# A change to a kernel

A Trainium2 kernel in raw Bass. Each change is traced through the code before it is run; then its result is given, and at the end why.

## The inputs

From the reference program:

~~~python
D_MODEL = 1024
BATCH = 1
SEQ = 512
DEPTH = 1
MIX_WIDTH = D_MODEL
ATT_WIDTH = MIX_WIDTH // 2
RWKV_WIDTH = MIX_WIDTH - ATT_WIDTH
HD_ATT = 64
H_ATT = ATT_WIDTH // HD_ATT
HD_RWKV = 64
H_RWKV = RWKV_WIDTH // HD_RWKV
Q_LORA = 256
KV_LATENT = 128
IDX_HEADS = 8
IDX_DIM = 64
TOPK_MAX = 256
Q_BLOCK = 128
NUM_BUCKETS = 32
MAX_DISTANCE = 128
DECAY_LORA = 64
AAA_LORA = 64
GATE_LORA = 160
GN_EPS = 64e-5
ATT_COLS = Q_LORA + KV_LATENT + IDX_DIM + IDX_HEADS
RWKV_COLS = 3 * RWKV_WIDTH + DECAY_LORA + AAA_LORA + GATE_LORA
IN_COLS = ATT_COLS + RWKV_COLS
D_FF = -(-8 * D_MODEL // 768) * 256
NORM_EPS = 1e-6
DEPTH_2 = 2
CHUNK = 64
RMS_EPS = 1e-6
D_FF_2 = 2816
POOL_WINDOWS = (2, 4, 8, 16)
POOL_GROUP = D_MODEL // 8
POOL_WIDTH = POOL_GROUP * len(POOL_WINDOWS)
FOX_HEADS = 8
FOX_HEAD_DIM = D_MODEL // (2 * FOX_HEADS)
FOX_WIDTH = FOX_HEADS * FOX_HEAD_DIM
AB_IN = POOL_WIDTH + 3 * FOX_WIDTH + FOX_HEADS
AB_MIX = POOL_WIDTH + FOX_WIDTH
MLA_HEADS = 16
MLA_V = 64
def setup_inputs(seed=0):
    out = dict(first_inputs(seed))
    for name, value in second_inputs(seed + 1).items():
        if name != "x":
            out[name + "_2"] = value
    return out
def setup_inputs(seed=0):
    import zlib
    import numpy as np
    out = dict(_drawn_inputs(seed))
    spreads = {}
    factors = {'mix_post_norm': 2.98,
     'ffn_post_norm': 3.696,
     'q_norm': 4.289,
     'kv_norm': 4.446,
     'idx_k_norm': 4.831,
     'w_decay_up': 8.0,
     'a0': 3.581,
     'k_k': 8.0,
     'k_a': 3.007,
     'ln_x_gain': 4.314,
     'ln_x_bias': 8.0,
     'mla_q_norm_2': 8.0,
     'mla_kv_norm_2': 8.0}
    for name, (base, spread) in spreads.items():
        noise = np.random.default_rng([zlib.crc32(name.encode()), seed]).standard_normal(out[name].shape)
        drawn = base * np.exp(spread * noise) if base else spread * noise
        out[name] = __import__('jax').numpy.asarray(drawn.astype(out[name].dtype))
    for name, factor in factors.items():
        out[name] = (out[name] * factor).astype(out[name].dtype)
    return out
~~~

## The kernel

This version passes the check below. Parts that the changes do not touch are left out, as marked.

~~~python
import math
from contextlib import ExitStack
import numpy as np
import concourse.bass as bass
from concourse import mybir
F32 = mybir.dt.float32
F32R = mybir.dt.float32r
I32 = mybir.dt.int32
ALU = mybir.AluOpType
ACT = mybir.ActivationFunctionType
AX = mybir.AxisListType
P = 128
T = 512
D = 1024
KD = D // P
F = 2816
KF = F // P
HD = 64
TB = T // P
# ... lines 20 to 46 left out
    at, out = base, {}
# ... lines 48 to 64 left out
    def add(self, name, count, src, marks=2, split=True):
# ... lines 66 to 83 left out
class Core:
    def __init__(self, nc, ctx, io, plan):
        self.nc, self.ctx, self.io, self.plan = nc, ctx, io, plan
        sb = lambda name, shape, dt=F32: ctx.enter_context(nc.sbuf_tensor(name, shape, dt))
# ... lines 88 to 96 left out
        self.bank = [ctx.enter_context(nc.psum_tensor(f"bank{i}", [P, 512], F32)) for i in range(8)]
# ... lines 98 to 102 left out
    def k(self, name):
        a, b = CONST[name]
        return self.const[:, a:b]
# ... lines 106 to 122 left out
class SumOfSquares:
    def __init__(self, K, st, tag, src, dst, bank):
        self.K, self.src, self.dst, self.bank = K, src, dst, bank
        self.s_sq, self.s_add, self.s_sum = st.sems(f"{tag}_squared", f"{tag}_added", f"{tag}_summed")
# ... lines 127 to 138 left out
        K, d = self.K, self.dst
# ... lines 140 to 147 left out
        K = self.K
        K.nc.scalar.activation(K.warm[:, :], K.k("eps")[:, 0:1], ACT.Sqrt)
class Rstd:
    def __init__(self, K, st, tag, bank, out, width, sums=None):
        self.K, self.bank, self.out, self.width, self.sums = K, bank, out, width, sums
        self.col = st.sb(f"{tag}_root", [P, TB])
        self.value = K.bank[out][:, :]
        self.s_root, self.s_inv, self.s_out = st.sems(f"{tag}_root", f"{tag}_inverse", f"{tag}_spread")
    def root(self, act):
        K = self.K
        if self.sums:
            act.wait_ge(self.sums.s_sum, 1)
        K.nc.scalar.activation(self.col[:, :], K.bank[self.bank][:, 0:TB], ACT.Sqrt, bias=K.k("eps")[:, 0:1],
                               scale=1.0 / self.width).then_inc(self.s_root, 1)
# ... lines 162 to 165 left out
        K = self.K
# ... lines 167 to 173 left out
class Split:
    PERIOD = 12
    def __init__(self, K, st, norm=None):
        self.K, self.nc, self.norm = K, K.nc, norm
        if norm:
            self.s_h, = st.sems("normed")
# ... lines 180 to 187 left out
        self.s_hh, self.s_hl, self.s_hl2 = st.sems("feat_high", "feat_low_even", "feat_low_odd")
    def high(self, act, name, r, t=0, words=SLOT):
        K, s = self.K, self.K.plan.segments[name]
# ... lines 191 to 196 left out
        self.nc.scalar.copy(self.wh[:, n % 2, 0:words], K.ring[:, n % RING, 0:words]).then_inc(K.high_done, 1)
    def low(self, dve, name, r, t=0, words=SLOT):
        K, s = self.K, self.K.plan.segments[name]
# ... lines 200 to 203 left out
    def chunk(self, pe, name, r, width, t=0):
        K, s = self.K, self.K.plan.segments[name]
# ... lines 206 to 225 left out
    def features_scalar(self, act):
        K = self.K
        if self.norm:
            for k in range(KD):
                act.wait_ge(self.s_h, k + 1)
                self.nc.scalar.copy(self.hh[:, k, :], K.h[:, k, :]).then_inc(self.s_hh, 1)
    def normed_vector(self, dve):
        K, v = self.K, self.nc.vector
        gain, shift = self.norm
        dve.wait_ge(self.rstd.s_out, 1)
        for k in range(KD):
            ins = v.scalar_tensor_tensor(K.h[:, k, :], K.x[:, k, :], gain(k), self.rstd.value, ALU.mult, ALU.mult)
            if shift:
                dve.drain()
                ins = v.tensor_scalar(K.h[:, k, :], K.h[:, k, :], shift(k), None, ALU.add)
            ins.then_inc(self.s_h, 1)
# ... lines 242 to 261 left out
    def feature(self, pe, k, wait, cols=slice(0, T)):
# ... lines 263 to 266 left out
    last, n = None, 0
# ... lines 268 to 275 left out
        last = pe.matmul(out, al, bh, start=False, stop=stop and cur is None)
# ... lines 277 to 279 left out
        last = pe.matmul(out, a, b, start=start and n == 0, stop=stop and n == len(pairs) - 1)
    return last
def stage(K, name):
    st = ExitStack()
# ... lines 284 to 293 left out
    st.sem = sem
    st.sb = lambda n, shape, dt=F32: st.enter_context(nc.sbuf_tensor(f"{name}_{n}", shape, dt))
    st.sems = lambda *ns: [sem(n) for n in ns]
    return st
def start_stage(K, xin_rows):
    nc, io = K.nc, K.io
    with stage(K, "start") as st:
        rows = st.sb("rows", [P, 2, P])
        xin = st.sb("xin", [P, TB, D])
        s_const, s_x, s_zero, s_turned, s_copied = st.sems("const", "x", "zero", "turned", "copied")
        s_rows, st.n_rows = st.sems("rows_a", "rows_b"), [0, 0]
# ... lines 305 to 313 left out
        with nc.Block() as block:
# ... lines 315 to 328 left out
            def _(dve):
                nc.vector.memset(rows[:, :, :], 0.0).then_inc(s_zero, 1)
# ... lines 331 to 337 left out
            def _(pe):
                pe.wait_ge(s_const, 16)
                pe.wait_ge(s_rows[0], 16 * st.n_rows[0])
                pe.transpose(K.bank[0][:, 0:N_A], rows[0:N_A, 0, :], K.k("ident")[0:N_A, 0:N_A]).then_inc(s_turned, 1)
                pe.wait_ge(s_rows[1], 16 * st.n_rows[1])
                pe.transpose(K.bank[1][:, 0:N_B], rows[0:N_B, 1, :], K.k("ident")[0:N_B, 0:N_B]).then_inc(s_turned, 1)
                pe.wait_ge(s_x, 16 * TB)
# ... lines 345 to 373 left out
class Modulation:
    def __init__(self, K, st, name, first):
        self.K, self.nc, self.name, self.first = K, K.nc, name, first
        self.seg = K.plan.segments[name]
        self.row = st.sb("row", [1, 2, WC])
        self.s_silu, self.s_row, self.s_turned = st.sems("silu_c", "row_out", "row_turned")
# ... lines 380 to 388 left out
        K = self.K
# ... lines 390 to 407 left out
        K = self.K
        self.nc.scalar.activation(K.coef[:, 0:8], K.par[:, COL["c"]:COL["c"] + 8], ACT.Silu).then_inc(self.s_silu, 1)
    def scalar(self, act):
        K = self.K
# ... lines 412 to 416 left out
        K, v, mod, coef = self.K, self.nc.vector, self.K.mod, self.K.coef
# ... lines 418 to 454 left out
        K.sum_bank = nxt.bank
def norm_stage(K, name, jobs, carry=False, loads=None):
    nc = K.nc
    with stage(K, name) as st:
        sq = st.sb("sq", [P, sum(len(job[0]) for job in jobs), T])
        s_w, = st.sems("written")
        sums, rstds, at = [], [], 0
        for j, (tiles, width, _) in enumerate(jobs):
# ... lines 463 to 466 left out
        with nc.Block() as block:
# ... lines 468 to 472 left out
            def _(act):
# ... lines 474 to 478 left out
                if carry:
                    for k in range(KD):
                        act.wait_ge(s_w, k + 1)
# ... lines 482 to 496 left out
            def _(dve):
# ... lines 498 to 501 left out
                for r, (tiles, _, write) in zip(rstds, jobs):
                    dve.wait_ge(r.s_out, 1)
                    for i in range(len(tiles)):
                        write(i, r.value, dve).then_inc(s_w, 1)
# ... lines 506 to 513 left out
    norm_stage(K, name, [(tiles_of(K.h), D, write)], carry=True)
# ... lines 515 to 526 left out
def ffn_stage(K, name, residual, norm):
# ... lines 528 to 530 left out
    with stage(K, name) as st:
        S = Split(K, st, norm)
        ah, al = st.sb("act_hi", [P, 8, T], F32R), st.sb("act_lo", [P, 8, T], F32R)
        g, a = st.sb("silu", [P, 2, T]), st.sb("act", [P, 2, T])
        s_silu, s_act, s_al, s_free = st.sems("silu", "act", "act_low", "out_read")
# ... lines 536 to 659 left out
def linear_stage(K, name, tiles, banks=8, scalar=lambda t: t % 2 == 1, extra=None, src=None, norm=None, carry=False):
# ... lines 661 to 663 left out
    with stage(K, name) as st:
        S = Split(K, st, norm)
        s_v, s_s = st.sems("vector_out", "scalar_out")
        nxt = SumOfSquares(K, st, "next", tiles_of(K.x), tiles_of(K.h), 7) if carry else None
        mine = [scalar(t) for t in range(len(tiles))]
        if "sems" in extra:
            extra["sems"](st)
# ... lines 671 to 677 left out
        with nc.Block() as block:
# ... lines 679 to 698 left out
            def evacuate(e, side, split):
                for n, (seg, j, words, members) in enumerate(chunks):
# ... lines 701 to 703 left out
                    for t in members:
                        if mine[t] == side:
                            e.wait_ge(K.tiles_done, plan.tile(seg, j, tiles[t][2]))
                            shape = tiles[t][5]
                            ins = tiles[t][6](K.bank[t % banks][0:shape[0], 0:shape[1]], "scalar" if side else "vector")
                            ins.then_inc(s_s if side else s_v, 1)
# ... lines 710 to 746 left out
def feature_pairs(c0, rows=P):
    return lambda S, pe, w, wait: (((w[0][:, k, c0:c0 + rows], w[1][:, k, c0:c0 + rows]), S.feature(pe, k, wait))
                                   for k in range(KD))
def token_pairs(b):
    return lambda S, pe, w, wait: ((S.feature(pe, k, wait, slice(b * P, (b + 1) * P)), (w[0][:, k, :], w[1][:, k, :]))
# ... lines 752 to 758 left out
    tiles = [(name, n // 2, n % 2, WC, feature_pairs((n % 2) * P), (P, T), evac(n), SLOT) for n in range(KD)]
    if residual:
        linear_stage(K, name, tiles, banks=7, scalar=lambda t: False, src=y, carry=True)
    else:
        linear_stage(K, name, tiles, src=y)
def finish_stage(K):
    nc = K.nc
    with stage(K, "finish") as st:
        out = st.sb("out", [P, TB, D])
        s_h, s_t, s_cv, s_ca, s_d = st.sems("normed", "turned", "copied_vector", "copied_scalar", "stored")
        R = Rstd(K, st, "norm", K.sum_bank, 7, D)
        with nc.Block() as block:
            @block.scalar
            def _(act):
                R.root(act)
                for half in range(2):
                    act.wait_ge(s_t, 4 * half + 4)
                    for t in (1, 3):
                        nc.scalar.copy(out[:, t, half * 512:half * 512 + 512], K.bank[2 * t + half][:, :]).then_inc(s_ca, 1)
# ... lines 778 to 798 left out
            def _(sp):
# ... lines 800 to 804 left out
                sp.wait_ge(s_d, 16 * 2 * TB)
def in_proj_stage(K, M, norm):
# ... lines 807 to 809 left out
    def shifted(t, rows, mu, dst):
        def go(bank, engine):
            nc.vector.wait_ge(box["part_done"], t - 2)
            return nc.vector.scalar_tensor_tensor(dst, bank, K.coef[0:rows, 40 + mu:41 + mu],
                                                  box["part"][0:rows, t % 2, 0:T], ALU.mult, ALU.add)
        return go
    tiles = [("in_q", 0, m, WC, feature_pairs(m * P), (P, T), copier(nc, M.cq[:, m, :]), SLOT) for m in range(2)]
# ... lines 817 to 821 left out
    for n, (seg, m, width, rows, dst) in enumerate((("in_lora", 0, WC, P, M.wa), ("in_lora", 1, WC, P, M.g), ("in_lora2", 0, 32, 32, M.g2))):
        tiles.append((seg, 0, m, width, feature_pairs(m * P, rows), (rows, T), shifted(15 + n, rows, 12 + n, dst[0:rows, :]), KD * width))
        mus.append(12 + n)
    def sems(st):
        box["wik"], box["wiw"] = st.sb("wik", [P, KD, 2 * IDX_D]), st.sb("wiw", [P, KD, 8])
        box["part"] = st.sb("part", [P, 2, T + 1])
        box["w"], box["side"], box["part_done"], box["zero"] = st.sems("side_in", "side", "part", "zero")
        box["evac"] = None
# ... lines 830 to 833 left out
    def tensor(pe):
        pe.wait_ge(box["w"], 48)
        product(pe, K.bank[6][:, :], [(box["wik"][:, k, :], K.h[:, k, :]) for k in range(KD)]).then_inc(box["side"], 1)
        for b in range(TB):
# ... lines 838 to 844 left out
    def helper(e, t, bank):
        seg, j, m, _, _, shape, _, _ = tiles[t]
        if mus[t] is None:
# ... lines 848 to 860 left out
    linear_stage(K, "inproj", tiles, banks=6, scalar=lambda t: False,
                 extra={"sems": sems, "box": box, "sync": sync, "tensor": tensor, "before": before, "helper": helper, "vector": vector}, norm=norm)
# ... lines 863 to 872 left out
def dsa_prep_stage(K, A, M):
    nc, io = K.nc, K.io
    with stage(K, "dsaprep") as st:
# ... lines 876 to 880 left out
        far = nc.dram_tensor("bias_by_distance", (8, 640), F32, kind="Internal").ap()
        s_rev, s_far, s_sh, s_pe, s_ev = st.sems("rev", "far", "sh", "pe", "ev")
# ... lines 883 to 885 left out
        idt = K.k("ident")
        put([(K.bank[0][0:8, :], rb[:, :], bucket[:, 0:512])], lambda: nc.scalar.copy(rev[:, 0:512], K.bank[0][0:8, :]))
        put([(K.bank[1][0:8, 0:128], rb[:, :], bucket[:, 512:640])],
            lambda: nc.scalar.activation(rev[:, 512:640], K.bank[1][0:8, 0:128], ACT.Copy, bias=-BIG, scale=0.0))
        n_rev = len(steps)
        put([(K.bank[2][:, n * P:(n + 1) * P], wuk[:, n * P:(n + 1) * P], None) for n in range(4)],
            lambda: nc.scalar.copy(wukt[:, :, :].rearrange("p a b -> p (a b)"), K.bank[2][:, :]))
        n_ukt = len(steps)
        put([(K.bank[3][:, b * P:(b + 1) * P], M.ckv[:, b * P:(b + 1) * P], None) for b in range(4)],
            lambda: nc.scalar.copy(A.ckvt[:, :, :].rearrange("p a b -> p (a b)"), K.bank[3][:, :]))
        for n in range(4):
            b = (4 + n) % 8
            put([(K.bank[b][:, :], wuq[:, k, n * P:(n + 1) * P], M.cq[:, k, :]) for k in range(2)],
                lambda n=n, b=b: nc.scalar.copy(q[:, n, :], K.bank[b][:, :]))
        n_q = len(steps)
        for n in range(4):
            put([(K.bank[n][:, :], wiq[:, k, n * P:(n + 1) * P], M.cq[:, k, :]) for k in range(2)],
                lambda n=n: nc.scalar.copy(A.iq[:, n, :], K.bank[n][:, :]))
        for h in range(8):
            r, b = slice((h % 2) * 64, (h % 2) * 64 + 64), (4 + h) % 8
            put([(K.bank[b][:, :], wukt[r, h // 2, :], q[r, h // 2, :])],
                lambda h=h, b=b: nc.scalar.mul(A.qa[:, h, :], K.bank[b][:, :], HD ** -0.5))
        n_flip = len(steps)
        for h in range(8):
            b = (4 + h) % 8
            put([(K.bank[b][:, :], K.k("flip"), shifted[:, h, :])],
                lambda h=h, b=b: nc.scalar.copy(A.bias[:, h, :], K.bank[b][:, :]))
        with nc.Block() as block:
            @block.sync
            def _(sp):
                sp.wait_ge(s_ev, n_rev)
# ... lines 917 to 920 left out
            def _(pe):
                pe.wait_ge(K.dsa_bias_in, 32)
                for n, (mms, _) in enumerate(steps):
# ... lines 924 to 928 left out
                    if need > 0:
                        pe.wait_ge(s_ev, need)
                    for m, (out, a, b) in enumerate(mms):
                        if b is None:
# ... lines 933 to 935 left out
                    last.then_inc(s_pe, 1)
            @block.scalar
            def _(act):
                for n, (_, evac) in enumerate(steps):
                    act.wait_ge(s_pe, n + 1)
                    evac().then_inc(s_ev, 1)
def topk_stage(K, A, M):
    nc = K.nc
    with stage(K, "topk") as st:
# ... lines 945 to 947 left out
        s_pe, s_relu, s_acc, s_done, s_mask = st.sems("dots", "relu", "acc", "scored", "masked")
        mod = Modulation(K, st, "mod3", 24)
        with nc.Block() as block:
# ... lines 951 to 954 left out
            def _(pe):
                for i in range(1, TB):
                    n = (i + 1) * P
                    for h in range(8):
                        m = (i - 1) * 8 + h
                        r = slice((h % 2) * 64, (h % 2) * 64 + 64)
                        if m >= 4:
                            pe.wait_ge(s_relu, m - 3)
                        pe.matmul(K.bank[m % 4][:, 0:n], A.iq[r, h // 2, i * P:(i + 1) * P], M.ik[r, 0:n],
                                  start=True, stop=True).then_inc(s_pe, 1)
                mod.tensor(pe)
            @block.scalar
            def _(act):
                for m in range(24):
                    n = (m // 8 + 2) * P
                    act.wait_ge(s_pe, m + 1)
# ... lines 971 to 975 left out
            def _(pool):
                for i in range(1, TB):
# ... lines 978 to 982 left out
            def _(dve):
                for m in range(24):
# ... lines 985 to 988 left out
                    if h == 0:
                        ins = nc.vector.tensor_scalar(acc, relu[:, m % 2, 0:n], w, None, ALU.mult)
                    else:
                        ins = nc.vector.scalar_tensor_tensor(acc, relu[:, m % 2, 0:n], w, acc, ALU.mult, ALU.add)
                    ins.then_inc(s_acc, 1)
                    if h == 7:
                        dve.drain()
                        dve.sem_inc(s_done, 1)
                    else:
                        dve.drain()
                for i in range(1, TB):
                    n = (i + 1) * P
                    buf = sc[:, i - 1, 0:n]
                    dve.wait_ge(s_mask, i)
                    for _ in range(TOPK // 8):
                        nc.vector.max(top[:, :], buf)
                        dve.drain()
                        nc.vector.match_replace(buf, top[:, :], buf, TAKEN)
# ... lines 1007 to 1013 stand in the diff
    shared = vw == 64
    with stage(K, name) as st:
        S = st.sb("S", [P, 6, T])
        pt = st.sb("pt", [P, 4, T])
        bm = st.sb("bm", [P, 4, T]) if prep else None
        stat = st.sb("stat", [P, 3, 4, 2])
        s_score, s_bm, s_biased, s_exp, s_norm, s_turned, s_pt, s_pv, s_out = st.sems(
            "scored", "bias_made", "biased", "exp", "normed", "turned", "probs_out", "pv", "out")
        lo = lambda h: (h % 2) * 64 if shared else 0
        width = lambda n: (items[n][1] + 1) * P
        with nc.Block() as block:
            @block.sync
            def _(sp):
                pass
            @block.tensor
            def _(pe):
                for j in range(NP + 3):
                    if j < NP:
                        if j >= 2:
# ... lines 1033 to 1039 stand in the diff
                            if m >= 2:
                                pe.wait_ge(s_pt, m - 1)
                            for s in range(items[m][1] + 1):
                                last = pe.transpose(K.bank[4 + m % 2][:, s * P:(s + 1) * P], S[:, m % 6, s * P:(s + 1) * P], K.k("ident"))
                            last.then_inc(s_turned, 1)
                    if j >= 3:
                        g = j - 3
                        pe.wait_ge(s_pt, 2 * g + 2)
                        if g >= 2 if shared else g >= 1:
                            pe.wait_ge(s_out, g - 1 if shared else 2 * g)
                        pair = (2 * g, 2 * g + 1)
                        blocks = items[2 * g][1] + 1
                        if shared:
                            for s in range(blocks):
                                for m in pair:
                                    h = items[m][0]
                                    last = pe.matmul(K.bank[6 + g % 2][lo(h):lo(h) + vw, 0:P], v(h, s), pt[:, m % 4, s * P:(s + 1) * P],
                                                     start=s == 0, stop=s == blocks - 1)
                            last.then_inc(s_pv, 1)
                        else:
                            for m in pair:
                                product(pe, K.bank[6 + m % 2][:, 0:P], [(v(items[m][0], s), pt[:, m % 4, s * P:(s + 1) * P])
                                                                        for s in range(blocks)]).then_inc(s_pv, 1)
            @block.gpsimd
            def _(pool):
                if prep:
                    for n, (h, i) in enumerate(items):
                        if n >= 4:
                            pool.wait_ge(s_biased, n // 2 - 1)
                        prep(pool, bm[:, n % 4, 0:width(n)], h, i).then_inc(s_bm, 1)
            @block.vector
            def _(dve):
                for j in range(NP + 1):
                    if j < NP:
                        at = stat[:, j % 3]
                        for n in (2 * j, 2 * j + 1):
                            h, i = items[n]
                            w = width(n)
                            dve.wait_ge(s_score, n + 1)
                            if prep:
# ... lines 1080 to 1082 left out
                            table = bm[:, n % 4, 0:w] if prep else bias(h, i)
# ... lines 1084 to 1087 left out
                    if j >= 1:
                        g = j - 1
                        at = stat[:, g % 3]
                        dve.wait_ge(s_exp, 2 * g + 2)
                        nc.vector.reciprocal(at[:, 3, :], at[:, 2, :])
                        dve.drain()
                        for m in (2 * g, 2 * g + 1):
                            w = width(m)
                            nc.vector.tensor_scalar(S[:, m % 6, 0:w], S[:, m % 6, 0:w], at[:, 3, m % 2:m % 2 + 1], None, ALU.mult).then_inc(s_norm, 1)
            @block.scalar
            def _(act):
                for j in range(NP + 3):
                    if j < NP:
                        act.wait_ge(s_biased, j + 1)
                        at = stat[:, j % 3]
                        for n in (2 * j, 2 * j + 1):
                            w = width(n)
                            nc.scalar.activation(S[:, n % 6, 0:w], S[:, n % 6, 0:w], ACT.Exp, bias=at[:, 1, n % 2:n % 2 + 1], scale=1.0,
                                                 accum_out=at[:, 2, n % 2:n % 2 + 1]).then_inc(s_exp, 1)
                    if 2 <= j <= NP + 1:
                        for m in (2 * j - 4, 2 * j - 3):
                            w = width(m)
# ... lines 1110 to 1112 left out
                            nc.scalar.copy(pt[:, m % 4, 0:w], K.bank[4 + m % 2][:, 0:w]).then_inc(s_pt, 1)
                    if j >= 3:
                        g = j - 3
                        h, i = items[2 * g]
                        if shared:
                            act.wait_ge(s_pv, g + 1)
                            nc.scalar.copy(dest(h, i), K.bank[6 + g % 2][:, 0:P]).then_inc(s_out, 1)
                        else:
                            for m in (2 * g, 2 * g + 1):
                                h, i = items[m]
                                act.wait_ge(s_pv, m + 1)
                                nc.scalar.copy(dest(h, i), K.bank[6 + m % 2][:, 0:P]).then_inc(s_out, 1)
def value_stage(K, A, y):
    nc = K.nc
    with stage(K, "value") as st:
        s_pe, = st.sems("pe")
        with nc.Block() as block:
            @block.tensor
            def _(pe):
                for h in range(8):
                    pe.matmul(K.bank[h // 2][(h % 2) * 64:(h % 2) * 64 + 64, :], A.wuv[:, h, :], A.o[:, h, :],
                              start=True, stop=True).then_inc(s_pe, 1)
            @block.vector
            def _(dve):
                for n in range(4):
                    dve.wait_ge(s_pe, 2 * n + 2)
# ... lines 1139 to 1141 left out
def mixer1(K, norm):
    nc = K.nc
    with ExitStack() as st:
        sb = lambda n, shape: st.enter_context(nc.sbuf_tensor(n, shape, F32))
# ... lines 1146 to 1153 left out
        with ExitStack() as as_:
# ... lines 1155 to 1157 left out
            A.iq, A.ckvt, A.bias = ab("iq", [P, 4, T]), ab("ckvt", [P, TB, P]), ab("bias", [P, 8, T])
# ... lines 1159 to 1166 left out
            def prep(pool, out, h, i):
                w = (i + 1) * P
                table = A.bias[:, h, 384 - i * P:384 - i * P + w]
                if i == 0:
                    return nc.gpsimd.tensor_copy(out, table)
                return nc.gpsimd.tensor_tensor(out, table, A.mask[:, i - 1, 0:w], ALU.add)
            attention_stage(K, "dsa", 8, P, lambda h, i: A.qa[:, h, i * P:(i + 1) * P], lambda h, w: M.ckv[:, 0:w],
                            lambda h, s: A.ckvt[:, s, :], P, lambda h, i: A.o[:, h, i * P:(i + 1) * P], prep=prep)
            value_stage(K, A, y)
        out_stage(K, "out1", lambda k: y[:, k, :], False)
def rwkv_prep_stage(K, M, R, p):
# ... lines 1178 to 1182 left out
    with stage(K, f"rprep{p}") as st:
        s_w, s_lora, s_dots, s_sig, s_kk, s_sq, s_norm, s_root, s_l, s_exp, s_bd, s_zero = st.sems(
            "w", "lora", "dots", "sigmoid", "kk", "square", "norm", "root", "logs", "exp", "scaled", "zero")
        mod = Modulation(K, st, f"mod2_{p}", 16 + 2 * p)
        with nc.Block() as block:
            @block.sync
            def _(sp):
                if p == 0:
                    sp.dma_start(R.wl[0:64, :], io["w_decay_up"][0]).then_inc(s_w, 16)
                    sp.dma_start(R.wl[64:128, :], io["w_aaa_up"][0]).then_inc(s_w, 16)
                K.stream(sp, K.plan.end(f"mod2_{p}") + RING)
            @block.tensor
            def _(pe):
                if p == 0:
                    pe.wait_ge(s_w, 32)
# ... lines 1198 to 1204 left out
            def _(act):
# ... lines 1206 to 1210 left out
                nc.scalar.activation(lw, K.bank[0][:, :], ACT.Sigmoid, bias=K.p("w0", p)).then_inc(s_sig, 1)
                act.wait_ge(s_dots, 2)
                nc.scalar.activation(a, K.bank[1][:, :], ACT.Sigmoid, bias=K.p("a0", p)).then_inc(s_sig, 1)
# ... lines 1214 to 1218 left out
                nc.scalar.activation(eA, eA, ACT.Exp).then_inc(s_exp, 1)
                nc.scalar.activation(eN, L, ACT.Exp, scale=-1.0).then_inc(s_exp, 1)
                nc.scalar.activation(eC, eC, ACT.Exp).then_inc(s_exp, 1)
                nc.scalar.activation(R.eP[:, :], L, ACT.Exp).then_inc(s_exp, 1)
                mod.scalar(act)
            @block.gpsimd
            def _(pool):
# ... lines 1226 to 1230 left out
                for hh in range(2):
                    q = slice(64 * hh, 64 * hh + 64)
                    nc.gpsimd.tensor_copy(R.bd[q, 5, :, q], chunks(v)[q])
                pool.wait_ge(s_bd, 1)
                pool.wait_ge(s_exp, 3)
                for hh in range(2):
                    q = slice(64 * hh, 64 * hh + 64)
# ... lines 1238 to 1240 left out
            def _(dve):
# ... lines 1242 to 1266 left out
                dve.wait_ge(s_exp, 1)
                for n, (x, e) in enumerate(((kk, eA), (a, eN), (k, eN))):
                    if n == 1:
                        dve.wait_ge(s_exp, 2)
# ... lines 1271 to 1273 left out
                dve.wait_ge(s_exp, 4)
                nc.vector.tensor_tensor(R.rt[:, :], r, R.eP[:, :], ALU.mult)
                mod.vector(dve)
def rwkv_chunk_stage(K, R, p, yout):
# ... lines 1278 to 1281 left out
    with stage(K, f"rchunk{p}") as st:
# ... lines 1283 to 1287 left out
                st.sb(f"{n}{g}", [P, 4, P]) for n in ("at", "akt", "nt", "t", "tt", "x", "rbk"))
            G.append(B)
        S = st.sb("state", [P, 2, P])
        s_pe, s_dve, s_act, s_sp, s_sv = st.sems("products", "vector_out", "scalar_out", "state_product", "state")
# ... lines 1292 to 1296 left out
        def group_steps(g):
# ... lines 1298 to 1329 left out
            for m, (n, dst) in enumerate(turns):
                extra.append((g, turn(n, b0 + 3), [("act", lambda dst=dst: a.copy(flat(dst), bank(3)))]))
            extra.append((g, full(lambda c: bd(BD_K, c), lambda c: bd(BD_A, c), b0 + 3),
                [("dve", lambda: v.tensor_tensor(B.akt[:, :, :], bank3(3), wide(K.k("strict")), ALU.mult))]))
            up = K.k("upto").unsqueeze(1).broadcast_to([P, 8, C])
# ... lines 1335 to 1337 left out
            extra.append((g, full(sl(B.akt), sl(B.vt), b0 + 3), [("act", lambda: a.copy(flat(B.akt), bank(3)))]))
            for s in LEVELS[1:]:
# ... lines 1340 to 1345 left out
                ev = [("dve", lambda: v.tensor_tensor(B.TT[:, :, :], bank3(2), B.TT[:, :, :], ALU.add))]
                if not last:
                    mms = full(sl(B.TT), sl(B.X), b0 + 1) + mms
                    ev = [("dve", lambda: v.tensor_tensor(B.T[:, :, :], bank3(1), B.T[:, :, :], ALU.add))] + ev
# ... lines 1350 to 1353 left out
            put(full(sl(B.TT), sl(B.at), b0), [("act", lambda: a.copy(flat(B.X), bank(0)))])
            put(full(sl(B.TT), sl(B.akt), b0 + 1), [("act", lambda: a.copy(flat(B.T), bank(1)))])
# ... lines 1356 to 1365 left out
            put(full(sl(B.bht), sl(takv), b0, P, 0, (sl(B.kht), sl(B.vt))),
                [("act", lambda: a.copy(R.Z[:, 4 * g:4 * g + 4, :].rearrange("p a b -> p (a b)"), bank(0)))])
            put(full(sl(takv), rb, b0 + 1, C, 0, (sl(B.vt), rk)),
                [("act", lambda: a.copy(sp4(R.Y), bank3(1)[:, :, 0:C]))])
            return out
        one, two = group_steps(0), group_steps(1)
        for x, z in zip(one, two):
# ... lines 1373 to 1376 left out
        with nc.Block() as block:
# ... lines 1378 to 1381 left out
            def _(pe):
                for n, (g, mms, _) in enumerate(steps):
# ... lines 1384 to 1389 left out
                    for out, l, r, start, stop in mms:
                        if r is None:
# ... lines 1392 to 1394 left out
                    last.then_inc(s_pe, 1)
# ... lines 1396 to 1404 left out
            def _(dve):
                for n, (g, _, evacs) in enumerate(steps):
                    if n_dve[n]:
                        dve.wait_ge(s_pe, n + 1)
# ... lines 1409 to 1423 left out
            def _(act):
                for n, (g, _, evacs) in enumerate(steps):
                    if n_act[n]:
                        act.wait_ge(s_pe, n + 1)
# ... lines 1428 to 1430 left out
def rwkv_finish_stage(K, M, y):
    nc, io = K.nc, K.io
    with stage(K, "rfin") as st:
# ... lines 1434 to 1437 left out
        s_w, s_mean, s_yc, s_sq, s_var, s_root, s_rk, s_bonus, s_done = st.sems(
            "w", "mean", "centred", "square", "var", "root", "rk", "bonus", "done")
        with nc.Block() as block:
            @block.sync
            def _(sp):
                sp.dma_start(wg[:, :], io["w_gate_up"][0, 0:P, :]).then_inc(s_w, 16)
                sp.dma_start(wg2[:, :], io["w_gate_up"][0, P:P + 32, :]).then_inc(s_w, 16)
            @block.tensor
            def _(pe):
                pe.wait_ge(s_w, 32)
# ... lines 1448 to 1459 left out
            def _(act):
                for p in range(4):
# ... lines 1462 to 1467 left out
                    nc.scalar.activation(rs[:, p % 2, :], K.bank[4 * (p % 2) + 3][:, :], ACT.Sqrt, bias=K.k("eps")[:, 1:2],
# ... lines 1469 to 1489 left out
def rwkv(K, M, y):
    nc = K.nc
    with ExitStack() as st:
        sb = lambda n, shape: st.enter_context(nc.sbuf_tensor(n, shape, F32))
        R = Bag()
# ... lines 1495 to 1506 left out
def ab_in_stage(K, B, norm):
    nc, io = K.nc, K.io
    tiles = []
# ... lines 1510 to 1513 left out
    for j in range(2):
        for b in range(TB):
# ... lines 1516 to 1518 left out
    def sems(st):
        box["w"], box["pe"] = st.sems("wf", "f")
    def sync(sp):
        sp.dma_start(wf[:, :, :], io["ab_w_in_2"][0].rearrange("(k p) n -> p k n", p=P)[:, :, AB_F:AB_F + 8]).then_inc(box["w"], 16)
    def tensor(pe):
        pe.wait_ge(box["w"], 16)
        product(pe, K.bank[7][0:8, :], [(wf[:, k, :], K.h[:, k, :]) for k in range(KD)]).then_inc(box["pe"], 1)
    def vector(dve):
        dve.wait_ge(box["pe"], 1)
        nc.vector.tensor_scalar(B.z[:, :], K.bank[7][0:8, :], K.p("ab_b_forget_2")[0:8, :], None, ALU.add)
    linear_stage(K, "abin", tiles, banks=7, extra={"sems": sems, "sync": sync, "tensor": tensor, "vector": vector}, norm=norm)
def fox_prep_stage(K, B, y):
    nc, io = K.nc, K.io
    with stage(K, "foxprep") as st:
        e, l, one = st.sb("e", [8, T]), st.sb("l", [8, T]), st.sb("one", [8, T])
        inv = st.sb("inv", [P, 4, T])
# ... lines 1535 to 1542 stand in the diff
                for g in range(4):
                    sp.dma_start(inv[:, g, :], io["window"][g].partition_broadcast(P)).then_inc(s_w, 16)
                sp.dma_start(wp[:, :, :], io["pool_w_2"][0].rearrange("g k n -> k g n")).then_inc(s_w, 16)
            @block.gpsimd
            def _(pool):
                nc.gpsimd.memset(B.u[:, :, 0:PAD], 0.0)
                nc.gpsimd.memset(acc[:, :, 0:PAD], 0.0)
                pool.drain()
                pool.wait_ge(s_w, 80)
                for g in range(4):
                    cur = B.u[:, g, :]
                    for n in range(g + 1):
                        d = 1 << n
                        nc.gpsimd.tensor_tensor(acc[:, n % 2, PAD:], cur[:, PAD:], cur[:, PAD - d:T + PAD - d], ALU.add)
                        pool.drain()
                        cur = acc[:, n % 2, :]
                    nc.gpsimd.tensor_tensor(dif[:, g, :], cur[:, PAD:], inv[:, g, :], ALU.mult)
                    pool.drain()
                    nc.gpsimd.tensor_tensor(dif[:, g, :], dif[:, g, :], B.u[:, g, PAD:], ALU.subtract).then_inc(s_pool, 1)
            @block.scalar
            def _(act):
                act.wait_ge(s_z, 1)
# ... lines 1565 to 1603 stand in the diff
def mixer2(K, norm):
    nc = K.nc
# ... lines 1606 to 1627 stand in the diff
MH = 16
TWO_PI_HI = 6.28125
TWO_PI_MID = float(np.float32(int((2 * math.pi - 6.28125) * 2 ** 20) / 2 ** 20))
TWO_PI_LO = 2 * math.pi - TWO_PI_HI - TWO_PI_MID
ROUND = 12582912.0
def mla_in_stage(K, B, norm):
    nc, io = K.nc, K.io
    w_in = io["mla_w_in_2"][0].rearrange("(k p) n -> p k n", p=P)
    tiles = [("mla_q", 0, m, WC, feature_pairs(m * P), (P, T), copier(nc, B.cq[:, m, :]), SLOT) for m in range(2)]
    tiles.append(("mla_kv", 0, 0, P, feature_pairs(0), (P, T), copier(nc, B.ckv[:, :]), KD * P))
    box = {}
    R = slice(64, 96)
    def sems(st):
        box["w"], box["pe"], box["pos"], box["ang"], box["sin"], box["rope"] = st.sems("wr", "rope", "pos", "angle", "sin", "rotated")
        box["wr"] = st.sb("wr", [P, KD, 2 * ROPE])
        box["pos_i"] = st.sb("pos_i", [P, T], I32)
        box["ang_t"], box["turn"] = st.sb("ang", [P, T]), st.sb("turn", [P, T])
# ... lines 1645 to 1684 left out
    linear_stage(K, "mlain", tiles, banks=4, scalar=lambda t: True,
                 extra={"sems": sems, "sync": sync, "tensor": tensor, "scalar": scalar, "before": before, "vector": vector}, norm=norm)
# ... lines 1687 to 1692 left out
def mla_prep_stage(K, B):
    nc, io = K.nc, K.io
    R = slice(64, 96)
    swap = K.h
    with stage(K, "mlaprep") as st:
        wq, wkv = B.wq, B.wkv
        s_pe, s_v, s_s, s_swap, s_q, s_rot, s_cos = st.sems("pe", "vector_out", "scalar_out", "swapped", "q", "rotated", "cos_part")
# ... lines 1700 to 1704 left out
        for b in range(TB):
# ... lines 1706 to 1708 left out
        with nc.Block() as block:
# ... lines 1710 to 1722 left out
            def _(pe):
                pe.wait_ge(K.mla_weights_in, 48)
                for t, (rows, _, pairs, _, _) in enumerate(steps):
                    if t >= 8:
                        pe.wait_ge(s_s if t % 2 else s_v, (t - 8) // 2 + 1)
                    product(pe, K.bank[t % 8][0:rows, :], pairs).then_inc(s_pe, 1)
            wide = lambda ap: ap[R, :].unsqueeze(1).broadcast_to([ROPE, 4, T])
            turned = lambda g: (B.Q[R, 4 * g:4 * g + 4, :], swap[R, 4 * (g % 2):4 * (g % 2) + 4, :])
            def rotate(g):
                q, w = turned(g)
# ... lines 1733 to 1737 left out
            def evacuate(e, side):
                for t, (rows, _, _, dst, scale) in enumerate(steps):
                    if side == 0 and t >= 12 and t % 4 == 0 and t // 4 - 3 < 4:
                        rotate(t // 4 - 3)
                    if t % 2 == side:
                        e.wait_ge(s_pe, t + 1)
                        if isinstance(dst, tuple):
                            copier(nc, dst[0])(K.bank[t % 8][0:64, :], "scalar" if side else "vector")
                            dst, rows = dst[1], slice(64, P)
                        else:
                            rows = slice(0, rows)
                        copier(nc, dst, scale)(K.bank[t % 8][rows, :], "scalar" if side else "vector").then_inc(s_s if side else s_v, 1)
            @block.scalar
            def _(act):
                nc.scalar.copy(B.K[R, :, :], B.kr[R, :].unsqueeze(1).broadcast_to([ROPE, MH, T]))
# ... lines 1753 to 1757 left out
            def _(pool):
                for g in range(4):
                    pool.wait_ge(s_q, g + 1)
                    q, _ = turned(g)
                    nc.gpsimd.tensor_tensor(q, q, wide(B.cos), ALU.mult).then_inc(s_cos, 1)
def mixer3(K, norm):
    nc = K.nc
    with ExitStack() as st:
        sb = lambda n, shape: st.enter_context(nc.sbuf_tensor(n, shape, F32))
        B = Bag()
        B.cq, B.ckv, B.sin, B.cos, B.kr = sb("mcq", [P, 2, T]), sb("mckv", [P, T]), sb("msin", [P, T]), sb("mcos", [P, T]), sb("mkr", [P, T])
        mla_in_stage(K, B, norm)
        with ExitStack() as inner:
            isb = lambda n, shape: inner.enter_context(nc.sbuf_tensor(n, shape, F32))
            B.V = isb("mV", [P, TB, 1024])
# ... lines 1773 to 1775 left out
def mla_body(K, B):
    nc = K.nc
    with ExitStack() as st:
# ... lines 1779 to 1785 left out
        r = lambda h: slice((h % 2) * 64, (h % 2) * 64 + 64)
        attention_stage(K, "mla", MH, QK, lambda h, i: B.Q[:, h, i * P:(i + 1) * P], lambda h, w: B.K[:, h, 0:w],
                        lambda h, s: B.V[:, s, h * 64:(h + 1) * 64], 64, lambda h, i: y[:, h // 2, i * P:(i + 1) * P],
                        bias=lambda h, i: K.k("chunked")[:, 384 - i * P:384 - i * P + (i + 1) * P])
def build(nc, io):
    plan = Plan()
    def cols(w, a, width):
        v = w.rearrange("(k p) n -> p k n", p=P)
        return lambda c: v[:, :, a + width * c:a + width * (c + 1)]
# ... lines 1795 to 1824 left out
        K = Core(nc, ctx, io, plan)
# ... lines 1826 to 1850 left out
    same = (i // C) == (j // C)
# ... lines 1852 to 1901 left out
~~~

## The check

Each version is built for the chip and then run in the instruction-level simulator with its race detector on. The run must end, and the outputs must be finite and agree with the reference within bounds. A version can fail by a data race, a semaphore race, a deadlock, NaN or inf, wrong values, a read of memory that it has not written, or a refusal by the build. The simulator fills memory that was never written with NaN and refuses most reads of bytes that still belong to an earlier tile.

## Change 1, to the kernel above

~~~diff
--- before.py
+++ after.py
@@ -1007,7 +1007,7 @@
                         dve.drain()
                     nc.vector.tensor_scalar(A.mask[:, i - 1, 0:n], buf, TAKEN, -BIG, ALU.not_equal, ALU.mult)
                 mod.vector(dve)
-def attention_stage(K, name, H, rows, q, k, v, vw, dest, bias=None, prep=None):
+def attention_stage(K, name, H, rows, q, k, v, vw, dest, bias=None, prep=None, decay=None):
     nc = K.nc
     items = [(h + e, i) for h in range(0, H, 2) for i in range(TB) for e in range(2)]
     N, NP = len(items), len(items) // 2
@@ -1033,7 +1033,13 @@
                             pe.wait_ge(s_biased, j - 1)
                         for n in (2 * j, 2 * j + 1):
                             h, i = items[n]
-                            pe.matmul(K.bank[n % 4][:, 0:width(n)], q(h, i), k(h, width(n)), start=True, stop=True).then_inc(s_score, 1)
+                            ins = pe.matmul(K.bank[n % 4][:, 0:width(n)], q(h, i), k(h, width(n)), start=True, stop=decay is None)
+                            if decay is None:
+                                ins.then_inc(s_score, 1)
+                        for n in (2 * j, 2 * j + 1) if decay else ():
+                            h, i = items[n]
+                            a, b = decay(h, i, width(n))
+                            pe.matmul(K.bank[n % 4][:, 0:width(n)], a, b, start=False, stop=True).then_inc(s_score, 1)
                     if 2 <= j <= NP + 1:
                         for m in (2 * j - 4, 2 * j - 3):
                             pe.wait_ge(s_norm, m + 1)
@@ -1535,8 +1541,9 @@
         wp = st.sb("wp", [P, 4, P])
         acc = st.sb("acc", [P, 2, T + PAD])
         dif = st.sb("dif", [P, 4, T])
-        s_w, s_z, s_exp, s_e1, s_ln, s_F, s_pe, s_ev, s_dif, s_pool, s_pp = st.sems(
-            "w", "z", "exp", "e1", "ln", "F", "turned", "out", "dif", "pool", "pooled")
+        ff, pick = st.sb("ff", [104, T]), st.sb("pick", [104, 4])
+        one_hot = K.k("ident")[0:104, :]
+        s_w, s_z, s_exp, s_e1, s_ln, s_F, s_pool, s_pp = st.sems("w", "z", "exp", "e1", "ln", "F", "pool", "pooled")
         with nc.Block() as block:
             @block.sync
             def _(sp):
@@ -1565,39 +1572,39 @@
                 nc.scalar.activation(e[:, :], e[:, :], ACT.Exp).then_inc(s_exp, 1)
                 act.wait_ge(s_e1, 1)
                 nc.scalar.activation(l[:, :], e[:, :], ACT.Ln).then_inc(s_ln, 1)
-                act.wait_ge(s_pe, 1)
-                nc.scalar.copy(B.F[:, :], K.bank[0][:, 0:32])
-                for h in range(8):
-                    act.wait_ge(s_pe, 2 + h)
-                    nc.scalar.copy(B.nF[:, h, :], K.bank[1 + h % 2][:, :]).then_inc(s_ev, 1)
+                act.wait_ge(s_F, 1)
+                for m in range(2):
+                    nc.scalar.mul(B.fq[:, m, :], ff[:, :], pick[:, m:m + 1])
             @block.vector
             def _(dve):
                 nc.vector.tensor_scalar(e[:, :], B.z[:, :], -1.0, None, ALU.mult)
                 nc.vector.memset(one[:, :], 1.0)
+                nc.vector.memset(ff[:, :], 1.0)
+                nc.vector.memset(B.fk[:, :], 1.0)
+                nc.vector.tensor_tensor(pick[:, :], one_hot[:, 0:8:2], one_hot[:, 32:40:2], ALU.add)
                 dve.drain()
+                for a in (64, 96):
+                    nc.vector.tensor_tensor(pick[:, :], pick[:, :], one_hot[:, a + 1:a + 9:2], ALU.add)
+                    dve.drain()
                 nc.vector.tensor_tensor(e[:, :], e[:, :], B.z[:, :], ALU.min).then_inc(s_z, 1)
                 dve.wait_ge(s_exp, 1)
                 nc.vector.tensor_scalar(e[:, :], e[:, :], 1.0, None, ALU.add).then_inc(s_e1, 1)
                 dve.wait_ge(s_ln, 1)
                 nc.vector.scalar_tensor_tensor(l[:, :], B.z[:, :], 0.0, l[:, :], ALU.min, ALU.subtract)
                 dve.drain()
-                nc.vector.tensor_tensor_scan(B.z[:, :], one[:, :], l[:, :], 0.0, ALU.mult, ALU.add)
+                nc.vector.tensor_tensor_scan(ff[0:8, :], one[:, :], l[:, :], 0.0, ALU.mult, ALU.add)
                 dve.drain()
-                nc.vector.tensor_scalar(e[:, :], B.z[:, :], -1.0, None, ALU.mult).then_inc(s_F, 1)
+                nc.vector.tensor_copy(ff[64:72, :], ff[0:8, :]).then_inc(s_F, 1)
+                for a in (32, 96):
+                    nc.vector.tensor_scalar(B.fk[a:a + 8, :], ff[0:8, :], -1.0, None, ALU.mult)
+                dve.drain()
+                for m in range(2, 4):
+                    nc.vector.tensor_scalar(B.fq[:, m, :], ff[:, :], pick[:, m:m + 1], None, ALU.mult)
                 for g in range(4):
                     dve.wait_ge(s_pp, g + 1)
                     nc.vector.tensor_scalar(y[:, g, :], K.bank[4 + g][:, :], K.p("pool_scale_2", g), None, ALU.mult)
             @block.tensor
             def _(pe):
-                pe.wait_ge(s_F, 1)
-                for b in range(TB):
-                    last = pe.transpose(K.bank[0][:, 8 * b:8 * b + 8], B.z[:, b * P:(b + 1) * P], K.k("ident")[0:8, 0:8])
-                last.then_inc(s_pe, 1)
-                for h in range(8):
-                    if h >= 2:
-                        pe.wait_ge(s_ev, h - 1)
-                    pe.matmul(K.bank[1 + h % 2][:, :], K.k("ident")[0:8, h:h + 1].broadcast_to([8, P]), e[:, :],
-                              start=True, stop=True).then_inc(s_pe, 1)
                 for g in range(4):
                     pe.wait_ge(s_pool, g + 1)
                     pe.matmul(K.bank[4 + g][:, :], wp[:, g, :], dif[:, g, :], start=True, stop=True).then_inc(s_pp, 1)
@@ -1606,22 +1613,21 @@
     with ExitStack() as st:
         sb = lambda n, shape: st.enter_context(nc.sbuf_tensor(n, shape, F32))
         B = Bag()
-        B.q, B.k, B.v, B.F = sb("fq", [P, 4, T]), sb("fk", [P, 4, T]), sb("fv", [P, TB, 512]), sb("fF", [P, 32])
-        B.nF = sb("fnF", [P, 8, T])
+        B.q, B.k, B.v = sb("fq", [P, 4, T]), sb("fk", [P, 4, T]), sb("fv", [P, TB, 512])
+        B.fq, B.fk = sb("fdecay_q", [104, 4, T]), sb("fdecay_k", [104, T])
         y = K.h
         with ExitStack() as inner:
             isb = lambda n, shape: inner.enter_context(nc.sbuf_tensor(n, shape, F32))
             B.u, B.wf, B.z = isb("fu", [P, 4, T + PAD]), isb("fwf", [P, KD, 8]), isb("fz", [8, T])
             ab_in_stage(K, B, norm)
             fox_prep_stage(K, B, y)
-        def prep(pool, out, h, i):
-            w = (i + 1) * P
-            nc.gpsimd.tensor_scalar(out, B.nF[:, h, 0:w], B.F[:, 8 * i + h:8 * i + h + 1], None, ALU.add)
-            pool.drain()
-            return nc.gpsimd.tensor_tensor(out[:, w - P:w], out[:, w - P:w], K.k("causal")[:, T - P:T], ALU.add)
         r = lambda h: slice((h % 2) * 64, (h % 2) * 64 + 64)
+        d = lambda h: slice((h % 2) * 64, (h % 2) * 64 + 40)
+        d = lambda h: slice((h % 2) * 64, (h % 2) * 64 + 40)
         attention_stage(K, "fox", 8, HD, lambda h, i: B.q[r(h), h // 2, i * P:(i + 1) * P], lambda h, w: B.k[r(h), h // 2, 0:w],
-                        lambda h, s: B.v[:, s, h * 64:(h + 1) * 64], 64, lambda h, i: y[:, 4 + h // 2, i * P:(i + 1) * P], prep=prep)
+                        lambda h, s: B.v[:, s, h * 64:(h + 1) * 64], 64, lambda h, i: y[:, 4 + h // 2, i * P:(i + 1) * P],
+                        bias=lambda h, i: K.k("causal")[:, 384 - i * P:384 - i * P + (i + 1) * P],
+                        decay=lambda h, i, w: (B.fq[d(h), h // 2, i * P:(i + 1) * P], B.fk[d(h), 0:w]))
         out_stage(K, "ab_out", lambda k: y[:, k, :], True)
 ROPE = 32
 QK = 96
~~~

### Trace

**Step 1. The hunks in order.**
- Signature: `attention_stage` gains `decay=None`.
- Score products: for fox, the q·k product in `K.bank[n % 4]` has `stop=False` and no increment. A second product with `start=False` carries `s_score`.
- foxprep allocations: `ff` [104, T], `pick` [104, 4] and the view `one_hot` are new. Semaphores `s_pe`, `s_ev`, `s_dif` go.
- foxprep ACT: copies to `B.F` and `B.nF` go. Two scaled copies into `B.fq[:, 0:2]` come, behind `s_F`.
- foxprep DVE: memsets, `pick`, a scan into `ff`, a copy to rows 64–71, negations into `B.fk`, and `B.fq[:, 2:4]`.
- foxprep PE: transposes and broadcasts in banks 0–2 go.
- mixer2: `B.F`, `B.nF` and `prep` go. `B.fq`, `B.fk`, `d` (twice), `bias` and `decay` come.

**Step 2. Does the 40-row product give F_q − F_k?**
`pick` starts as `one_hot[:, 0:8:2]` plus `one_hot[:, 32:40:2]`, so column m has ones at partitions 2m and 32+2m. The loop over 64 and 96 adds columns `a + 1:a + 9:2`, which puts ones at 65+2m and 97+2m. The largest column touched is 103, inside the 128-wide identity.

`ff` holds F in rows 0–7 and 64–71, and 1.0 elsewhere. `B.fk` holds −F in rows 32–39 and 96–103, and 1.0 elsewhere.

For h=0, m=0, rows 0:40: row 0 gives F_0(q)·1, row 32 gives 1·(−F_0(k)), and the other rows are zero in `fq`. For h=5, m=2, rows 64:104: row 69 gives F_5(q)·1 and row 101 gives 1·(−F_5(k)). For h=7, rows 71 and 103 do it. The old table was −F(k) plus the per-query F, so the sum is the same quantity. Rows 8–31 and 72–95 were set to 1.0 by memset, so no NaN enters through a zero weight.

**Step 3. Are the DVE writes ordered before their reads?**
The five opening instructions end in `dve.drain()`. Each `pick` addition reads the drained `pick` and is itself drained. The negation of `B.z` in `e` is also drained before the `min`.

The scan `tensor_tensor_scan(ff[0:8, :], ...)` follows the drained subtract of `l` and overwrites the drained memset. It is drained before `tensor_copy(ff[64:72, :], ff[0:8, :])`. The two `fk` negations read only `ff[0:8]`, and their destination memset was drained long before. A drain then precedes the `fq` multiplies, which read rows 64–71. On a Vector queue, where the Trainium skill's VectorE page warns that back-to-back reads can be stale, every dependent pair here has a drain or a semaphore wait between.

**Step 4. Does ACT see finished `ff` and `pick`?**
`act.wait_ge(s_F, 1)` is met only by the increment on the copy to rows 64–71. The scan, `pick` and the memsets were drained earlier in that queue. Afterwards DVE only reads `ff` and `pick`. ACT writes `B.fq[:, 0]` and `[:, 1]`, DVE writes 2 and 3, so the writes are disjoint. `s_F` has one increment and one value waited for.

**Step 5. Do the removed semaphores leave a waiter?**
The old PE block waited on `s_F` and `s_ev`, ACT on `s_pe`; all those lines go together. The chain left is `s_z` (DVE) → `s_exp` (ACT) → `s_e1` → `s_ln` → `s_F`. PE waits on `s_pool` 1..4 from Pool, DVE on `s_pp` 1..4. No cycle arises, since Pool depends on DMA alone. The pooled products write banks 4–7, which DVE reads only after the matching `s_pp`.

**Step 6. Operand legality.**
Partition starts are 0, 32, 64, 96 with at most 40 rows from 64, 8 from 96 and 104 from 0. The two-input DVE instructions, `one_hot` with `one_hot`, `pick` with `one_hot`, `e` with `B.z`, `B.z` with `l` and `one` with `l`, all start at partition 0, so none has inputs in different quadrants. `nc.scalar.mul(..., pick[:, m:m + 1])` gives a [104, 1] fp32 scale; the ScalarE page allows a per-partition pointer scale. Whether this builder's `mul` accepts it is not printed, a small doubt. The old GpSimd tensor work disappears, and no GpSimd operand is in PSUM.

**Step 7. Accumulation in the score banks.**
j=0: q·k for n=0 to bank 0 and n=1 to bank 1, then decay to bank 0 and bank 1. j=1: banks 2 and 3. j=2 reuses banks 0 and 1 after `pe.wait_ge(s_biased, j - 1)`, value 1. j=15: n=30, 31 in banks 2 and 3 after value 14.

Could the second group's start clear the first group's bits? The PSUM page says clearing reaches only the written bank, and the two open groups are in different banks. The decay product has the same columns 0:width(n) and 128 output partitions as its q·k, so it adds everywhere.

Could q·k and decay use different row tiles in one bank, which would collide? Head 0 uses rows 0–63 then 0–39; head 1 uses 64–127 then 64–103. A 40-row operand spans more than one 32-row strip, so it falls in the same 64-row half as its head's q·k. Different halves always go to different banks, n even against n odd. In a tile size of 64 both products share one tile and finish in program order.

`s_score` still rises once per n in order, now on the final product, so `dve.wait_ge(s_score, n + 1)` sees the sum.

**Step 8. The mask.**
The bias slice for i=0 is columns 384:512, for i=1 256:512, for i=3 0:512; widths 128, 256, 512 match `width(n)`. The removed `prep` used `K.k("causal")[:, T - P:T]`, columns 384:512, on the last block, so the diagonal block is aligned. The earlier columns must be zero in rows of every partition; the definition of `causal` is left out. Its use up to T implies at least 512 columns, and a causal table offset by 384 has zeros there. The `bias(h, i)` branch is already in the passing text for mla. The lines that combine table and score (1084–1087) are left out; the table choice itself is printed.

With `prep` None, `bm` is None and Pool does nothing, so `s_bm` is not needed unless the hidden lines wait on it outside `if prep`; mla follows that path.

**Step 9. Lifetimes and space.**
`B.fq` and `B.fk` belong to mixer2's outer stack, alive through attention. They are written in foxprep's block and read by PE in a later one, with a block end between, as there was for `B.F`. Space: 8 + 2 KiB replace 16 KiB plus 128 bytes, and foxprep adds about 2 KiB, so no growth. The duplicate `d` is harmless.

**Step 10. Weighing.**
No printed line yields a race, a stuck wait or an unwritten read. The riskiest new access is the `start=False` product into `K.bank[n % 4]` from rows `d(h)`; it is closed by `d` starting at the same 0 or 64 as `r(h)` and by `s_score` sitting on the last product. Residual doubt is the unseen left part of `causal` and the pointer form of `scalar.mul`. The forecast is that the version will pass.

Verdict before the run: it passes the check (chance of passing: 84 in 100).

### Result

The version passed the check. It also gave the right result on a Trainium2 chip.

## Why change 1 passed

A near version failed with a data race:

~~~text
PsumBankConflict: PSUM bank conflict (core 0): PE WRITE(bank1) and the earlier PE WRITE(bank1) both use PSUM bank 1, partitions 0-31, and nothing orders them: the earlier instruction is PE instruction #6074 and engine PE is only synchronized with PE instructions through #6072. PSUM collision: two Tensor Engine matmuls from different row tiles (stationary operands at SBUF partitions 64 and 0, tiling mode 64x128) write the same PSUM bank quadrant (partitions 0-127 and 0-127) without ordering. The PE array runs different row tiles of one tiling mode concurrently; on trn2 this is NRT error 1004 (PSUM_COLLISION) at 4 or more fp32 columns per matmul and silently wrong sums at 1-2 columns.
[cut]
~~~

From that version to this one (the hunks that bear on the fault; 3 others are left out):

~~~diff
--- before.py
+++ after.py
@@ -1589,9 +1593,12 @@
                 nc.vector.scalar_tensor_tensor(l[:, :], B.z[:, :], 0.0, l[:, :], ALU.min, ALU.subtract)
                 dve.drain()
-                nc.vector.tensor_tensor_scan(ff[0:8, :], one[:, :], l[:, :], 0.0, ALU.mult, ALU.add).then_inc(s_F, 1)
+                nc.vector.tensor_tensor_scan(ff[0:8, :], one[:, :], l[:, :], 0.0, ALU.mult, ALU.add)
                 dve.drain()
-                nc.vector.tensor_scalar(B.fk[32:40, :], ff[0:8, :], -1.0, None, ALU.mult)
-                for h in range(1, 8, 2):
-                    nc.vector.tensor_scalar(B.fq[:, h, :], ff[:, :], pick[:, h:h + 1], None, ALU.mult)
+                nc.vector.tensor_copy(ff[64:72, :], ff[0:8, :]).then_inc(s_F, 1)
+                for a in (32, 96):
+                    nc.vector.tensor_scalar(B.fk[a:a + 8, :], ff[0:8, :], -1.0, None, ALU.mult)
+                dve.drain()
+                for m in range(2, 4):
+                    nc.vector.tensor_scalar(B.fq[:, m, :], ff[:, :], pick[:, m:m + 1], None, ALU.mult)
                 for g in range(4):
                     dve.wait_ge(s_pp, g + 1)
@@ -1608,5 +1615,5 @@
         B = Bag()
         B.q, B.k, B.v = sb("fq", [P, 4, T]), sb("fk", [P, 4, T]), sb("fv", [P, TB, 512])
-        B.fq, B.fk = sb("fdecay_q", [40, 8, T]), sb("fdecay_k", [40, T])
+        B.fq, B.fk = sb("fdecay_q", [104, 4, T]), sb("fdecay_k", [104, T])
         y = K.h
         with ExitStack() as inner:
@@ -1617,8 +1624,9 @@
         r = lambda h: slice((h % 2) * 64, (h % 2) * 64 + 64)
         d = lambda h: slice((h % 2) * 64, (h % 2) * 64 + 40)
+        d = lambda h: slice((h % 2) * 64, (h % 2) * 64 + 40)
         attention_stage(K, "fox", 8, HD, lambda h, i: B.q[r(h), h // 2, i * P:(i + 1) * P], lambda h, w: B.k[r(h), h // 2, 0:w],
                         lambda h, s: B.v[:, s, h * 64:(h + 1) * 64], 64, lambda h, i: y[:, 4 + h // 2, i * P:(i + 1) * P],
                         bias=lambda h, i: K.k("causal")[:, 384 - i * P:384 - i * P + (i + 1) * P],
-                        decay=lambda h, i, w: (B.fq[:, h, i * P:(i + 1) * P], B.fk[:, 0:w]))
+                        decay=lambda h, i, w: (B.fq[d(h), h // 2, i * P:(i + 1) * P], B.fk[d(h), 0:w]))
         out_stage(K, "ab_out", lambda k: y[:, k, :], True)
 ROPE = 32
~~~

The easiest place to break is the second score product, which goes into the same bank as the first with no wait between them. The rule, stated by the PSUM page and by the message, is that TensorE matmuls from different row tiles of one tiling mode may not write one bank × quadrant unordered.

For an odd head, the q·k product reads `B.q[r(h), ...]`, partitions 64–127. `d = lambda h: slice((h % 2) * 64, (h % 2) * 64 + 40)` puts the decay operands at 64–103. A 40-row operand needs the 64-row tile, so both products sit in one row tile and finish in order. Even heads do the same at 0. Items alternate parity, so the two halves use different banks of `n % 4`.

The near version passed `B.fq[:, h, ...]` and `B.fk[:, 0:w]`, 40-row buffers starting at partition 0 for every head. For n=1 the product at 64 and the decay product at 0 both wrote bank 1. The message gives exactly that: stationary operands at 64 and 0, mode 64x128, bank 1. The 104-row buffers and the second copies at `ff[64:72, :]` and `B.fk[96:104]` are what let the odd half move. The simulator and a chip run both pass.

The trace in hindsight. Step 7 decided it: it asked whether q·k and decay could use different row tiles in one bank, and closed that with the equal starts of `r(h)` and `d(h)`. Step 2 holds on recount: head 5 uses rows 69 and 101, and the largest identity column is 103. With 32 items, the last pair is n=30 and 31 in banks 2 and 3.

The result settles the doubt in step 6 about a [104, 1] scale in `nc.scalar.mul`. Step 8 guessed at the left-out `causal` table and left-out bias lines; the correct outputs settle both for these inputs.

To carry over. When a second matmul is added that accumulates into the same PSUM bank as a row-tiled one, check that its stationary and moving operands start in the same row tile as the first matmul's, for every parity of head.
